# A change to a kernel

A Trainium2 kernel in raw Bass. Each change is traced through the code before it is run; then its result is given, and at the end why.

## The inputs

From the reference program:

~~~python
D_MODEL = 1024
BATCH = 1
SEQ = 256
DEPTH = 1
CHUNK = 64
HEAD_DIM = 64
N_RWKV_HEADS = 8
N_FOX_HEADS = 8
D_RWKV = N_RWKV_HEADS * HEAD_DIM
D_FOX = N_FOX_HEADS * HEAD_DIM
D_MIX = D_RWKV + D_FOX
DECAY_LORA = 64
AAA_LORA = 64
GATE_LORA = 128
R_OFF = 0
K_OFF = D_RWKV
V_OFF = 2 * D_RWKV
WD_OFF = 3 * D_RWKV
AD_OFF = WD_OFF + DECAY_LORA
GD_OFF = AD_OFF + AAA_LORA
RWKV_COLS = GD_OFF + GATE_LORA
FOX_COLS = 4 * D_FOX + N_FOX_HEADS
D_IN = RWKV_COLS + FOX_COLS
Q_BLOCK = 128
N_EXPERTS = 32
TOP_K = 4
D_EXPERT = D_MODEL
SWIGLU_ALPHA = 1.702
SWIGLU_LIMIT = 7.0
EXPERT_BLOCK = 256
NORM_EPS = 1e-6
GN_EPS = 64e-5
N_MOD = 6
kernel_name = 'hybrid_rwkv7_fox_moe_adaln_block'
_drawn_inputs = setup_inputs
def setup_inputs(seed: int = 0):
    key = jax.random.key(seed)
    ks = jax.random.split(key, 32)
    f32 = jnp.float32
    L = DEPTH
    nrm = lambda k, shape, s: jax.random.normal(k, shape, f32) * s
    gain = lambda k, shape: 1.0 + 0.05 * jax.random.normal(k, shape, f32)
    return {
        'x': nrm(ks[0], (BATCH, SEQ, D_MODEL), 1.0),
        'c': nrm(ks[1], (BATCH, D_MODEL), 1.0),
        'w_ada': nrm(ks[2], (L, D_MODEL, N_MOD * D_MODEL), D_MODEL ** -0.5),
        'b_ada': nrm(ks[3], (L, N_MOD * D_MODEL), 0.02),
        'norm1_g': gain(ks[4], (L, D_MODEL)),
        'w_in': nrm(ks[5], (L, D_MODEL, D_IN), D_MODEL ** -0.5),
        'mu_shift': jax.random.uniform(ks[6], (L, RWKV_COLS), f32),
        'w0': jax.random.uniform(ks[7], (L, D_RWKV), f32, -6.0, -1.0),
        'w2': nrm(ks[8], (L, DECAY_LORA, D_RWKV), 0.5 * DECAY_LORA ** -0.5),
        'a0': nrm(ks[9], (L, D_RWKV), 0.5),
        'a2': nrm(ks[10], (L, AAA_LORA, D_RWKV), AAA_LORA ** -0.5),
        'g2': nrm(ks[11], (L, GATE_LORA, D_RWKV), GATE_LORA ** -0.5),
        'k_k': 0.85 + nrm(ks[12], (L, D_RWKV), 0.05),
        'k_a': gain(ks[13], (L, D_RWKV)),
        'r_k': nrm(ks[14], (L, N_RWKV_HEADS, HEAD_DIM), 0.1),
        'gn_w': gain(ks[15], (L, D_RWKV)),
        'gn_b': nrm(ks[16], (L, D_RWKV), 0.02),
        'b_f': jax.random.uniform(ks[17], (L, N_FOX_HEADS), f32, 1.0, 5.0),
        'q_norm_g': gain(ks[18], (L, HEAD_DIM)),
        'k_norm_g': gain(ks[19], (L, HEAD_DIM)),
        'o_norm_g': gain(ks[20], (L, HEAD_DIM)),
        'w_out': nrm(ks[21], (L, D_MIX, D_MODEL), D_MIX ** -0.5),
        'norm2_g': gain(ks[22], (L, D_MODEL)),
        'w_router': nrm(ks[23], (L, D_MODEL, N_EXPERTS), D_MODEL ** -0.5),
        'b_router': nrm(ks[24], (L, N_EXPERTS), 0.01),
        'w_gate_up': nrm(ks[25], (L, N_EXPERTS, D_MODEL, 2 * D_EXPERT), D_MODEL ** -0.5),
        'b_gate_up': nrm(ks[26], (L, N_EXPERTS, 2 * D_EXPERT), 0.02),
        'w_down': nrm(ks[27], (L, N_EXPERTS, D_EXPERT, D_MODEL), D_EXPERT ** -0.5),
        'b_down': nrm(ks[28], (L, N_EXPERTS, D_MODEL), 0.02),
        'final_g': gain(ks[29], (D_MODEL,)),
    }
def setup_inputs(seed=0):
    import zlib
    import numpy as np
    out = dict(_drawn_inputs(seed))
    spreads = {}
    factors = {'gn_w': 2.972,
     'gn_b': 4.077,
     'q_norm_g': 4.365,
     'k_norm_g': 4.3,
     'b_router': 3.106,
     'b_gate_up': 6.822,
     'b_down': 8.0}
    for name, (base, spread) in spreads.items():
        noise = np.random.default_rng([zlib.crc32(name.encode()), seed]).standard_normal(out[name].shape)
        drawn = base * np.exp(spread * noise) if base else spread * noise
        out[name] = jnp.asarray(drawn.astype(out[name].dtype))
    for name, factor in factors.items():
        out[name] = (out[name] * factor).astype(out[name].dtype)
    return out
~~~

## The kernel

This version passes the check below. Parts that the changes do not touch are left out, as marked.

~~~python
import concourse.bass as bass
from concourse import mybir
from contextlib import ExitStack
F32 = mybir.dt.float32
F32R = mybir.dt.float32r
BF16 = mybir.dt.bfloat16
I32 = mybir.dt.int32
I8 = mybir.dt.int8
U32 = mybir.dt.uint32
ALU = mybir.AluOpType
ACT = mybir.ActivationFunctionType
AX = mybir.AxisListType
P = 128
D = 1024
KT = D // P
T = 256
TT = T // P
# ... lines 18 to 24 left out
NE = 32
TOPK = 4
CT = 4
CAP = P // CT
NQ = D // CT
MAXB = T // CAP
TABLES = 7
KSTEPS = 4
NI = NE + T * TOPK // CAP
# ... lines 34 to 40 left out
BLK = 64
# ... lines 42 to 63 left out
def build(nc, x, c, w_ada, b_ada, norm1_g, w_in, mu_shift, w0, w2, a0, a2, g2, k_k, k_a, r_k, gn_w,
# ... lines 65 to 67 left out
    with ctx:
        sems = {}
        def S(name):
            if name not in sems:
                sems[name] = ctx.enter_context(nc.semaphore(name))
            return sems[name]
        def place(name, shape, dt, offset):
            n = {I8: 1, BF16: 2}.get(dt, 4)
            for d in shape[1:]:
                n *= d
            assert offset + n <= nc.sbuf_usable_end, (name, offset + n - nc.sbuf_usable_end)
            return nc.alloc_sbuf_tensor_at(name, list(shape), dt, offset=offset), offset + (n + 31) // 32 * 32
        class Region:
            def __init__(self, offset):
                self.at = offset
            def __call__(self, name, shape, dt=F32):
                t, self.at = place(name, shape, dt, self.at)
                return t
        both = Region((nc.sbuf_base + 63) // 64 * 64)
        raw = both("raw", [P, RING, KT, NC])
        ident = both("ident", [P, P])
        items = both("items", [1, NI + 3], I32)
        n_items = both("n_items", [1, 2], I32)
        last_item = both("last_item", [1, NE], I32)
        first_item = both("first_item", [1, NE + 1], I32)
        hback = place("hback", [P, P], F32, both.at)[0]
        pos = both("pos", [P, TT, NE])
        gates = both("gates", [P, TT, NE])
        slots = both("slots", [P, CAP])
        shT = both("shT", [P, 2, CT])
        base = both.at
        SLOT = 4096
        moe = Region(base + 17 * SLOT)
        aT = moe("aT", [P, 4, 2, CAP])
        gated = moe("gated", [P, 4, 2, CAP])
        sig = gated
        ups = moe("ups", [P, 4, 2, CAP])
        evy = moe("evy", [P, NQ])
        assert moe.at <= base + 18 * SLOT
        moe = Region(base + 18 * SLOT)
        xT = moe("xT", [P, 2, CT, CAP])
# ... lines 109 to 125 stand in the diff
        scat = moe("scat", [P, T])
        onehot = moe("onehot", [P, TT, CAP])
        bias_i = moe("bias_i", [P, 4, 4])
        late = moe.at
        spare = moe("spare", [P, 1])
        ones = moe("ones", [P, P])
        order = place("order", [1, NE], I32, moe.at)[0]
        hsum = moe("hsum", [P, CAP])
        dn2 = [place(f"dn2_{u}", [P, n], F32, base + at * SLOT)[0] for u, at, n in ((0, 19, 4 * D), (2, 25, 2 * D))]
        def at_slot(n, name, shape, dt=F32, off=0):
            return place(name, shape, dt, base + n * SLOT + off)[0]
# ... lines 137 to 191 left out
        LR = place("LR", [P, NU, 4, P], F32, ring_at + 4 * KT * NC * 4)[0]
        t_at = ring_at + SRING * KT * NC * 4
        Td = place("Td", [P, NU, BLK], F32, t_at)[0]
        TdT = place("TdT", [P, NU, BLK], F32, t_at + 4096)[0]
        XT_ = place("XT_", [P, 2, GU8 * BLK], F32, t_at + 12288)[0]
        tail = Region(base + 25 * SLOT)
# ... lines 198 to 207 left out
        csw = tail("csw", [P, KT, CAP])
        selm = tail("selm", [P, 3 * CT])
# ... lines 210 to 222 left out
        assert tail.at <= late, tail.at - late
# ... lines 224 to 232 left out
        shrow = at_slot(9, "shrow", [CT, 2 * P])
# ... lines 234 to 243 left out
        rt = Region(base + 17 * SLOT)
        brt = rt("brt", [P, NE])
        logits = rt("logits", [P, TT, NE + TOPK])
        others = rt("others", [P, TT, NE + TOPK])
        top8 = rt("top8", [P, TT, 8])
        texp = rt("texp", [P, TT, NE])
        tsum = rt("tsum", [P, TT])
        shprod = rt("shprod", [P, KT, NE])
        sel = rt("sel", [P, TT, NE])
        nblk = rt("nblk", [P, NE])
        ends = rt("ends", [P, NE + 1])
        stri = rt("stri", [P, P])
# ... lines 256 to 261 stand in the diff
        shcol = rt("shcol", [P, KT])
        shw = rt("shw", [P, NE])
        rs2 = rt("rs2", [P, 2])
        assert rt.at <= base + 18 * SLOT
        x1q = at_slot(16, "x1q", [P, NC], off=2048)
        gate2 = at_slot(8, "gate2", [P, D])
        yo = at_slot(4, "yo", [P, TT, D])
# ... lines 269 to 308 left out
        def gu_src(e, v):
            return gu_view[bass.ds(e, 1), :, v:v + 1, :].rearrange("e p v n -> (e p) (v n)")
        def gu_half(e, u):
            return gu_view[bass.ds(e, 1), :, u // 2:u // 2 + 1, u % 2 * 2 * D:(u % 2 + 1) * 2 * D].rearrange("e p v n -> (e p) (v n)")
        def dn_src(e, u, n=1):
            return dn_view[bass.ds(e, 1), :, u // 2:u // 2 + 1, u % 2 * 2 * D:(u % 2 + n) * 2 * D].rearrange("e p a n -> (e p) (a n)")
# ... lines 315 to 346 left out
        def pairs(b, at=0):
            return slice(at + b, at + NC, 4)
# ... lines 349 to 356 left out
        def _(sp):
# ... lines 358 to 404 left out
            for u in (7, 4, 5, 6, 2):
                if u == 2:
                    sp.wait_ge(S("gate2_ready"), 1)
                sp.wait_ge(*free[u])
                load_gu_half(sp, 1, u, 1)
            sp.wait_ge(S("items_ready"), 2)
# ... lines 411 to 414 left out
            def expert_at(n):
                return sp.value_load(order[0:1, n], min_val=0, max_val=NE - 1)
# ... lines 417 to 421 left out
            before = sp.value_load(last_item[0:1, 0:1], min_val=0, max_val=NI)
            next_gu(2, before, 0)
            sp.wait_ge(S("items_ready"), TABLES)
            with sp.Fori(1, NE // 2 - 1) as q:
                for p in range(2):
                    n = 2 * q + p
                    before = sp.value_load(last_item[0:1, bass.ds(n - 2, 1)], min_val=0, max_val=NI)
                    next_dn(expert_at(bass.ds(n, 1)), before, p)
                    before = sp.value_load(last_item[0:1, bass.ds(n - 1, 1)], min_val=0, max_val=NI)
                    next_gu(expert_at(bass.ds(n + 1, 1)), before, 1 - p)
            before = sp.value_load(last_item[0:1, NE - 4:NE - 3], min_val=0, max_val=NI)
            next_dn(expert_at(slice(NE - 2, NE - 1)), before, 0)
            before = sp.value_load(last_item[0:1, NE - 3:NE - 2], min_val=0, max_val=NI)
# ... lines 435 to 437 left out
            before = sp.value_load(last_item[0:1, NE - 2:NE - 1], min_val=0, max_val=NI)
# ... lines 439 to 446 left out
        def _(pool):
            made = [0]
            def step(ins):
                made[0] += 1
                ins.then_inc(S("pool_step"), 1)
                pool.wait_ge(S("pool_step"), made[0])
            g = nc.gpsimd
            def keep(t, pattern, base_, mult, op=ALU.is_ge, fill=0.0):
                step(g.affine_select(out=t, in_=t, compare_op=op, fill=fill, base=base_,
                                     pattern=pattern, channel_multiplier=mult))
            step(g.memset(ident[:, :], 0.0))
            keep(ident[:, :], [[-1, P]], 0, 1, ALU.not_equal, 1.0)
            step(g.memset(csw[:, :, :], 0.0))
            step(g.memset(selm[:, :], 0.0))
            g.memset(ones[:, :], 1.0).then_inc(S("consts"), 1)
# ... lines 462 to 468 left out
            keep(causal[:, :], [[-1, P]], 0, 1, ALU.is_ge, -1e30)
            for half in range(2):
                rows = slice(half * HD, half * HD + HD)
                step(g.tensor_copy(hsum[:, half:half + 1], blk[:, half * HD:half * HD + 1]))
                step(g.tensor_copy(identd[rows, :], ident[rows, rows]))
            step(g.memset(hsum[:, 2:CAP], 0.0))
            step(g.tensor_scalar(center[:, :], blk[:, :], -1.0 / HD, None, ALU.mult))
            g.tensor_tensor(center[:, :], center[:, :], ident[:, :], ALU.add).then_inc(S("consts"), 1)
# ... lines 477 to 489 left out
            g.iota(slots[:, :], pattern=[[1, CAP]], base=1, channel_multiplier=0,
                   allow_small_or_imprecise_dtypes=True).then_inc(S("consts"), 1)
# ... lines 492 to 494 left out
            for t in (Td, TdT):
                g.tensor_copy(t[:, :, :], identd[:, :].unsqueeze(1).to_broadcast([P, NU, BLK])).then_inc(S("T_ident"), 1)
# ... lines 497 to 501 left out
            for part in range(4):
                hs = slice(2 * part, 2 * part + 2)
                mask = causal[:, :].unsqueeze(1).to_broadcast([P, 2, P])
# ... lines 505 to 515 left out
            g.memset(zero[:, :], 0.0).then_inc(S("consts"), 1)
# ... lines 517 to 524 left out
            for n, t in enumerate((gate1, scale2)):
                row = (0, 2)[n]
                pool.dma_start(t[:, :], mod_d[row * D:(row + 1) * D].partition_broadcast(P))\
# ... lines 528 to 535 left out
            for q in range(CT):
                half = q // 2
                pool.dma_start(bdn[q * NE:(q + 1) * NE, :], b_down[0][:, half * NC:(half + 1) * NC]).then_inc(S("late2_in"), 16)
            for q in range(CT):
                pool.dma_start(bgu[q * NE:(q + 1) * NE, :], b_gate_up[0][:, q * NC:(q + 1) * NC]).then_inc(S("late2_in"), 16)
            pool.dma_start(gate2[:, :], mod_d[3 * D:4 * D].partition_broadcast(P)).then_inc(S("late2_in"), 16)
            step(g.memset(stri[:, :], 1.0))
            keep(stri[:, :], [[1, P]], -1, -1)
            for q in range(CT):
                rows = slice(q * CAP, (q + 1) * CAP)
                step(g.iota(item_of[rows, :], pattern=[[CAP, 3]], base=-1, channel_multiplier=1,
                            allow_small_or_imprecise_dtypes=True))
                step(g.iota(seat_of[rows, :], pattern=[[0, 1]], base=-4, channel_multiplier=1,
# ... lines 549 to 555 stand in the diff
                for t in range(TT):
                    ins = g.tensor_tensor(gatehot[:, t, :, :], onehot[:, t, :].unsqueeze(1).to_broadcast([P, CT, CAP]),
# ... lines 558 to 567 stand in the diff
        def _(act_e):
            a = nc.scalar
            nrows = 0
            for name, src in (('c', c[0]), ('norm1_g', norm1_g[0]), ('mu_shift', mu_shift[0]), ('w0', w0[0]),
                              ('a0', a0[0]), ('k_k', k_k[0]), ('k_a', k_a[0]), ('gn_w', gn_w[0]),
                              ('gn_b', gn_b[0]), ('b_ada', b_ada[0, 0:2 * D])):
                n = src.shape[0] // P
                act_e.dma_start(rowv[ROW[name]:ROW[name] + n, :], src.rearrange("(r n) -> r n", n=P))\
# ... lines 576 to 781 left out
            a.activation(spare[:, :], ident[:, 0:1], ACT.Exp)
# ... lines 783 to 787 left out
            for half in range(2):
                pair = slice(2 * half, 2 * half + 2)
                i = a.activation(biasT[:, :, :, pair], bT[:, :, :, pair], ACT.Identity, bias=float(half))
            i.then_inc(S("biasT_ready"), 1)
# ... lines 792 to 794 left out
            def take_gu(i):
                act_e.wait_ge(S("gu_mm"), 8 * i + 8)
                act_e.wait_ge(S("turned"), i + 1)
# ... lines 798 to 806 left out
            def sigmoid(i):
                act_e.wait_ge(S("gate_ready"), i + 1)
                a.activation(sig[:, :, :, :], gated[:, :, :, :], ACT.Silu, scale=ALPHA).then_inc(S("sig_ready"), 1)
# ... lines 810 to 814 left out
            def last_slab(e, after):
                act_e.wait_ge(S("items_ready"), TABLES)
                following = act_e.value_load(order[0:1, e], min_val=0, max_val=NE - 1)
                act_e.wait_ge(S("dn_mm"), 4 * after)
                load_dn(act_e, following, 3, 0)
            act_e.wait_ge(S("moe_free"), 1)
            take_xg(0)
            act_e.wait_ge(S("gT_mm"), 1)
            a.activation(gT[:, :], bank[6][:, 0:T], ACT.Copy).then_inc(S("gT_ready"), 1)
            act_e.wait_ge(S("late2_in"), 16 * 10)
            for j in range(CT):
                rows = slice(j * CAP, (j + 1) * CAP)
                i = a.activation(gate2q[rows, :], gate2[rows, j * NQ:(j + 1) * NQ], ACT.Copy, scale=1.0 / ALPHA)
# ... lines 828 to 835 stand in the diff
                    first, e = after, 2 * q + p
                    after = act_e.value_load(first_item[0:1, bass.ds(e + 1, 1)], min_val=1, max_val=NI)
                    with act_e.Fori(first, after) as i:
                        item(i)
                    last_slab(bass.ds(e + 1, 1), after)
            after = act_e.value_load(first_item[0:1, NE - 2:NE - 1], min_val=1, max_val=NI)
            for p in range(2):
                first = after
                after = act_e.value_load(first_item[0:1, NE - 1 + p:NE + p], min_val=1, max_val=NI)
# ... lines 845 to 848 left out
            a.activation(spare[:, :], ident[:, 0:1], ACT.Sqrt)
# ... lines 850 to 864 left out
        def _(dve):
            v = nc.vector
            made = [0]
            def step(ins):
                made[0] += 1
                ins.then_inc(S("dve_step"), 1)
                dve.wait_ge(S("dve_step"), made[0])
            def ts(out_, in_, s1, s2, op0, op1=None):
                return v.tensor_scalar(out_, in_, s1, s2, op0, op1) if op1 is not None \
                    else v.tensor_scalar(out_, in_, s1, None, op0)
            def stt(out_, in0, s, in1, op0, op1):
                return v.scalar_tensor_tensor(out=out_, in0=in0, scalar=s, in1=in1, op0=op0, op1=op1)
# ... lines 877 to 881 left out
            step(ts(colof('q_norm_g'), colof('q_norm_g'), HD ** -0.5, None, ALU.mult))
            dve.wait_ge(S("ss_ready"), TT)
            ts(ss[:, :], ss[:, :], 1.0 / D, NORM_EPS, ALU.mult, ALU.add).then_inc(S("ms_ready"), 1)
            dve.wait_ge(S("rms_ready"), 1)
            step(v.reciprocal(rs[:, :], rs[:, :]))
            for t in range(TT):
                ts(x_sb[:, t, :], x_sb[:, t, :], rs[:, t:t + 1], None, ALU.mult).then_inc(S("xn_ready"), 1)
            dve.wait_ge(S("csig"), 1)
            dve.wait_ge(S("consts"), 2)
            tt(csw[:, :, 0], csil[:, :], colof('c', 0, 8), ALU.mult).then_inc(S("csw_ready"), 1)
            v.tensor_reduce(sumsel[:, :], ident[:, :].rearrange("p (q c) -> p c q", q=CT)[:, 0:NROWS, :], AX.X,
                            ALU.add).then_inc(S("csw_ready"), 1)
            v.tensor_copy(selm[:, CT:2 * CT], ident[:, 0:P:CAP]).then_inc(S("csw_ready"), 1)
            dve.wait_ge(S("csw_ready"), 2)
            v.tensor_copy(hback[:, :].rearrange("p (h c) -> p h c", h=2),
                          sumsel[:, 0:2].unsqueeze(2).to_broadcast([P, 2, HD])).then_inc(S("hback_ready"), 1)
# ... lines 898 to 900 left out
            step(stt(modc[:, 8:16], modc[:, 8:16], 1.0, colof('norm1_g', 0, 8), ALU.add, ALU.mult))
            v.memset(ss[:, :], 0.0).then_inc(S("modc_ready"), 1)
            for k in range(4, KT):
                dve.wait_ge(S("xnT"), k // 2 + 1)
                ts(hT[:, k, :], bank[k // 2][:, (k % 2) * T:(k % 2) * T + T], modc[:, 8 + k:9 + k], modc[:, k:k + 1], ALU.mult, ALU.add)\
                    .then_inc(S("hT_rest"), 1)
            def shift(n, j):
# ... lines 908 to 913 left out
                for t, m in enumerate(tiles):
                    i = stt(dst[:, t, :], dtmp[:, t, :], colof('mu_shift', m), pz[:, m, 1:T + 1],
# ... lines 916 to 918 left out
            def inverse(t, cols, k):
                dve.wait_ge(S("hrms"), k)
                step(v.reciprocal(t[:, 0:cols], t[:, 0:cols]))
                v.memset(spare[:, :], 0.0).then_inc(S("inv_ready"), 1)
            def pairs_of(b):
                return bank[b][:, :].rearrange("p (m t) -> p m t", m=2)
            dve.wait_ge(S("consts"), 3)
            shift(0, 3)
            dve.wait_ge(S("lora_ev"), 2)
            step(ts(logd[:, :, :], logd[:, :, :], -EXPM05, None, ALU.mult))
# ... lines 929 to 936 left out
            tt(d1c, cumc, cumc[:, :, HD - 1:HD].to_broadcast([P, NF * TT, P]), ALU.subtract)\
# ... lines 938 to 943 left out
            tt(dtmp[:, :, P:T], cum[:, :, 0:P], cum[:, :, P - 1:P].to_broadcast([P, NF, P]), ALU.subtract)\
# ... lines 945 to 948 left out
            for m in range(NF):
                i = ts(kk_f[:, m, :], k_f[:, m, :], colof('k_k', m), None, ALU.mult)
# ... lines 951 to 953 left out
            for m in range(NF):
                i = ts(dtmp[:, m, :], a_f[:, m, :], -1.0, colof('k_a', m), ALU.add, ALU.mult)
            step(i)
            step(stt(k_f[:, :, :], dtmp[:, :, :], 1.0, k_f[:, :, :], ALU.add, ALU.mult))
            dve.wait_ge(S("sums_mm"), 1)
            ts(kinv[:, :], bank[2][:, 0:T], 1e-24, None, ALU.max).then_inc(S("hms"), 1)
            shift(2, 0)
            inverse(kinv, T, 1)
            for m in range(NF):
                i = stt(dtmp[:, m, :], r_f[:, m, :], colof('r_k', m), k_f[:, m, :], ALU.mult, ALU.mult)
# ... lines 964 to 976 left out
            stt(nBr[:, :, :, :].rearrange("p m c t -> p (m c t)"), b_f_[:, :, :].rearrange("p m t -> p (m t)"), -1.0,
# ... lines 978 to 986 left out
            stt(nBb[:, :, :], b_f_[:, :, 0:P], -1.0, logd[:, :, P:T], ALU.mult, ALU.mult)\
                .then_inc(S("tm_src"), 1)
            def take_lr(us):
                for u in us:
                    dve.wait_ge(S("lr_mm"), u + 1)
                    b = bank[4 + u % 4][:, :].rearrange("p (a b t) -> p a (b t)", a=2, b=2)
                    v.copy_predicated(LR[:, u, :, :].rearrange("p (a b) t -> p a (b t)", a=2),
                                      lrmask[:, :, :].rearrange("p b t -> p (b t)").unsqueeze(1)
                                      .to_broadcast([P, 2, 2 * P]), b).then_inc(S("lr_ev"), 1)
# ... lines 996 to 1004 left out
            for g in range(2):
                dve.wait_ge(S("nL_T"), g + 1)
                us = slice(8 * g, 8 * g + 8)
                v.copy_predicated(Td[:, us, :], levd[:, 0:1, :].to_broadcast([P, GU8, BLK]),
                                  bank[6 + g][:, :].rearrange("p (u t) -> p u t", u=GU8))
                for half in range(2):
                    rows, other = halves(half)
                    i = v.copy_predicated(TdT[other, us, :], levdT[other, 0:1, :].to_broadcast([HD, GU8, BLK]),
# ... lines 1013 to 1015 left out
            ts(qkinv[:, :], bank[5][:, :], 1.0 / HD, NORM_EPS, ALU.mult, ALU.add).then_inc(S("hms"), 1)
            inverse(qkinv, 2 * T, 2)
            def update(s):
# ... lines 1019 to 1021 left out
                if s < STEPS - 2:
                    v.copy_predicated(Td[:, us, :], levd[:, n:n + 1, :].to_broadcast([P, GU8, BLK]),
                                      bank[6][:, :].rearrange("p (u t) -> p u t", u=GU8))
                    v.copy_predicated(TdT[:, us, :], levdT[:, n:n + 1, :].to_broadcast([P, GU8, BLK]),
# ... lines 1026 to 1029 left out
            def norm_qk(n, name):
                w = pf[:, 4 * n:4 * n + 4, :]
                dve.wait_ge(S("sums_mm"), 9 + 2 * n)
                for t in range(2):
                    i = stt(w[:, t::2, :], w[:, t::2, :], colof(name), pairs_of(2 + t), ALU.mult, ALU.mult)
# ... lines 1035 to 1041 left out
            step(ts(ncum[:, :], fz[:, :], -1.0, None, ALU.mult))
# ... lines 1043 to 1045 left out
            step(stt(fz[:, :], fz[:, :], 0.0, ncum[:, :], ALU.min, ALU.subtract))
            v.tensor_tensor_scan(ncum[:, :], ones[0:NH, 0:1].to_broadcast([NH, T]), fz[:, :], 0.0,
# ... lines 1048 to 1050 left out
            for m in range(NF):
                i = stt(bonus[:, m, :], bonus[:, m, :], colof('gn_b', m), g_f[:, m, :], ALU.add, ALU.mult)
            step(i)
            def weigh(h):
                dve.wait_ge(S("s_mm"), h + 1)
                if h >= 2:
                    dve.wait_ge(S("pr_T"), h - 1)
                p_h = pr[:, h % 2, :]
                b = bank[h % 2]
                dve.wait_ge(S("tiles_ready"), h // 2 + 1)
                tt(p_h[:, 0:P], b[:, 0:P], cumm[:, h, :], ALU.add)
                tt(p_h[:, P:3 * P], b[:, P:3 * P], cumb[:, h, :], ALU.add).then_inc(S("s_ev"), 1)
                dve.wait_ge(S("s_ev"), h + 1)
                v.tensor_reduce(rmax[:, h % 2, 0:1], p_h[:, 0:P], AX.X, ALU.max)
                step(v.tensor_reduce(rmax[:, h % 2, 1:2], p_h[:, P:3 * P], AX.X, ALU.max))
                ts(rmax[:, h % 2, :], rmax[:, h % 2, :], -1.0, None, ALU.mult).then_inc(S("smax"), 1)
            def normalize(h):
# ... lines 1068 to 1070 left out
                ts(p_h[:, 0:P], p_h[:, 0:P], rinv[:, h % 2, 0:1], None, ALU.mult)
                ts(p_h[:, P:3 * P], p_h[:, P:3 * P], rinv[:, h % 2, 1:2], None, ALU.mult)\
                    .then_inc(S("pr_ready"), 1)
            for h in range(4):
                if h:
                    normalize(h - 1)
                weigh(h)
# ... lines 1078 to 1085 left out
            weigh(4)
            update(11)
            dve.wait_ge(S("ogate"), 1)
            step(ts(pf[:, 12:16, :], pf[:, 12:16, :], colof('o_norm_g'), None, ALU.mult))
            normalize(4)
            weigh(5)
# ... lines 1092 to 1095 left out
            weigh(6)
            dve.wait_ge(S("sums_mm"), 13)
            for m in range(NF):
                dve.wait_ge(S("ysq_ready"), m // 2 + 1)
                i = stt(yT[:, m, :], bank[(7, 4)[m // 2]][:, (m % 2) * T:(m % 2) * T + T], colof('gn_w', m), g_f[:, m, :],
# ... lines 1101 to 1104 left out
            ts(yinv[:, :], bank[6][:, 0:T], 1.0 / HD, GN_EPS, ALU.mult, ALU.add).then_inc(S("hms"), 1)
            inverse(yinv, T, 3)
            weigh(7)
# ... lines 1108 to 1119 left out
            ts(oinv[:, :], bank[0][:, 0:T], 1.0 / HD, NORM_EPS, ALU.mult, ALU.add).then_inc(S("hms"), 1)
# ... lines 1121 to 1130 left out
                dve.wait_ge(S("wo_mm"), n + 1)
                step(tt(xtmp[:, :], bank[WO_BANK[n]][:, :], gate1[:, cols], ALU.mult))
                tt(x1[:, t, cols], xtmp[:, :], x1[:, t, cols], ALU.add).then_inc(S("x1_ready"), 1)
                dve.wait_ge(S("x1_ready"), n + 1)
                tt(h2[t][:, cols], x1[:, t, cols], scale2[:, cols], ALU.mult).then_inc(S("h2p_ready"), 1)
                if n < 2:
                    dve.wait_ge(S("opened"), 2)
                    v.tensor_copy(bank[SUM_BANK[n]][:, :], x1[:, t, cols]).then_inc(S("x1_moved"), 1)
# ... lines 1139 to 1144 stand in the diff
            v.tensor_reduce(shw[:, :], shprod[:, :, :].rearrange("p k e -> p e k"), AX.X, ALU.add).then_inc(S("shw_ready"), 1)
            add_mix(1)
            add_mix(2)
            dve.wait_ge(S("ss_ready"), TT + 2)
            step(ts(ss2[:, 0:1], ss2[:, 0:1], 1.0 / D, NORM_EPS, ALU.mult, ALU.add))
            stt(ss2[:, 0:1], ss2[:, 1:2], 1.0 / D, ss2[:, 0:1], ALU.mult, ALU.add).then_inc(S("ms_ready"), 1)
            dve.wait_ge(S("late2_in"), 16 * 10)
            for half in range(2):
# ... lines 1153 to 1165 left out
            step(ts(ss2[:, 2:3], ss2[:, 2:3], 1.0 / D, NORM_EPS, ALU.mult, ALU.add))
            stt(ss2[:, 2:3], ss2[:, 3:4], 1.0 / D, ss2[:, 2:3], ALU.mult, ALU.add).then_inc(S("ms_ready"), 1)
# ... lines 1168 to 1171 left out
            for t in range(TT):
                i = stt(logits[:, t, 0:NE], bank[3][:, t * NE:(t + 1) * NE], rs2[:, t:t + 1], shw[:, :], ALU.mult, ALU.add)
# ... lines 1174 to 1181 left out
            tt(sel[:, :, :], others[:, :, 0:NE], logits[:, :, 0:NE], ALU.not_equal).then_inc(S("sel_ready"), 1)
            tt(texp[:, :, :], logits[:, :, 0:NE], top8[:, :, 0:1].to_broadcast([P, TT, NE]), ALU.subtract)\
                .then_inc(S("tdiff"), 1)
            v.memset(bias_i[:, :, :], 0.0).then_inc(S("moe_free"), 1)
            ranks = bank[2][:, 0:TT * NE].rearrange("p (t e) -> p t e", t=TT)
            dve.wait_ge(S("sel_ready"), 1)
            dve.wait_ge(S("rank_mm"), 1)
            step(stt(pos[:, :, 0:1], ranks[:, :, 0:1], 1.0, sel[:, :, 0:1], ALU.add, ALU.mult))
            for t in range(TT):
                i = ts(onehot[:, t, :], slots[:, :], pos[:, t, 0:1], None, ALU.is_equal)
            i.then_inc(S("onehot_ready"), 1)
            dve.wait_ge(S("texp_ready"), 1)
            step(tt(texp[:, :, :], texp[:, :, :], sel[:, :, :], ALU.mult))
            step(v.tensor_reduce(tsum[:, :], texp[:, :, :], AX.X, ALU.add))
            step(v.reciprocal(tsum[:, :], tsum[:, :]))
            tt(gates[:, :, :], texp[:, :, :], tsum[:, :].unsqueeze(2).to_broadcast([P, TT, NE]), ALU.mult)\
                .then_inc(S("sel_ready"), 1)
            dve.wait_ge(S("rank_mm"), 2)
            step(ts(nblk[:, :], bank[5][:, 2 * NE:3 * NE], 1.0, 15.25, ALU.max, ALU.add))
            step(ts(nblk[:, :], nblk[:, :], 1.0 / CAP, ROUND, ALU.mult, ALU.add))
            step(ts(nblk[:, :], nblk[:, :], -ROUND, None, ALU.add))
# ... lines 1203 to 1208 stand in the diff
            def take_xT(i):
                dve.wait_ge(S("xT_mm"), i + 1)
                tt(xT[:, :, :, :].rearrange("p b q c -> p (b q) c"),
                   bank[3][:, 0:T].rearrange("p (b q c) -> p (b q) c", b=2, q=CT),
# ... lines 1213 to 1254 stand in the diff
                    self.i, self.at = i, {}
                def step(self, name, ins):
                    self.at[name] = len(self.at) + 1
                    ins.then_inc(S("item_step"), 1)
                def wait(self, name):
                    dve.wait_ge(S("item_step"), self.i * K + self.at[name])
            def select(i):
                e_i = dve.value_load(items[0:1, bass.ds(i + 1, 1)], min_val=0, max_val=NE - 1)
                for t in range(TT):
                    ins = ts(onehot[:, t, :], slots[:, :], pos[:, t, bass.ds(e_i, 1)], None, ALU.is_equal)
                ins.then_inc(S("onehot_ready"), 1)
            def pick_tokens(i, body):
                body.step("slots", ts(slots[:, :], slots[:, :], float(CAP), None, ALU.add))
                body.wait("slots")
                dve.wait_ge(S("xg_mm"), i + 1)
                dve.wait_ge(S("gatehot_ready"), i + 1)
                select(i + 1)
            def pick_bias(i, body):
# ... lines 1273 to 1278 stand in the diff
                body.wait("bias")
                body.step("gate", tt(gated[:, :, :, :], turned[:, :, 0:2, :],
                                     bias_i[:, :, 0:2].unsqueeze(3).to_broadcast([P, 4, 2, CAP]), ALU.add))
                body.wait("gate")
                ts(gated[:, :, :, :], gated[:, :, :, :], LIMIT, None, ALU.min).then_inc(S("gate_ready"), 1)
                tt(ups[:, :, :, :], turned[:, :, 2:4, :],
                   bias_i[:, :, 2:4].unsqueeze(3).to_broadcast([P, 4, 2, CAP]), ALU.add).then_inc(S("tr_ev"), 1)
            def act(i, body):
                dve.wait_ge(S("tr_ev"), i + 2)
                body.step("clip", ts(ups[:, :, :, :], ups[:, :, :, :], 1.0 - LIMIT, 1.0 + LIMIT, ALU.max, ALU.min))
                dve.wait_ge(S("sig_ready"), i + 1)
                body.wait("clip")
                if not isinstance(i, int):
                    dve.wait_ge(S("dn_mm"), 4 * i)
                tt(aT[:, :, :, :], sig[:, :, :, :], ups[:, :, :, :], ALU.mult).then_inc(S("aT_ready"), 1)
            def take_y(i):
                dve.wait_ge(S("dn_mm"), 4 * i + 4)
# ... lines 1296 to 1305 stand in the diff
                take_xT(i + 1)
                assert len(body.at) == K
            n_it = dve.value_load(n_items[0:1, 0:1], min_val=0, max_val=NI - NE) + NE
            item(0)
            with dve.Fori(1, n_it) as i:
                item(i)
            take_y(n_it - 1)
            dve.wait_ge(S("end_in"), 16)
            dve.wait_ge(S("scattered"), n_it + 1)
            def mean(t):
                dve.wait_ge(S("ss_ready"), TT + 4 + 2 * t + 2)
                step(ts(ss3[:, 2 * t:2 * t + 1], ss3[:, 2 * t:2 * t + 1], 1.0 / D, NORM_EPS, ALU.mult, ALU.add))
                stt(ss3[:, 2 * t:2 * t + 1], ss3[:, 2 * t + 1:2 * t + 2], 1.0 / D, ss3[:, 2 * t:2 * t + 1], ALU.mult, ALU.add)\
# ... lines 1319 to 1322 left out
            def finish(n):
                t, cols = n // 2, slice(n % 2 * NC, (n % 2 + 1) * NC)
                dve.wait_ge(S("ss_ready"), TT + 5 + n)
                stt(yo[:, t, cols], bank[SUM_BANK[n]][:, :], rs3[:, t:t + 1], fg[:, cols], ALU.mult, ALU.mult)\
# ... lines 1327 to 1336 left out
        def _(pe):
            mm, tr = nc.tensor.matmul, nc.tensor.transpose
            pe.wait_ge(S("consts"), 1)
            pe.wait_ge(S("rows_in"), 16 * NROWDMA)
            tr(bank[5][:, 0:NROW], rowv[:, :], ident[0:NROW, 0:NROW]).then_inc(S("rowsT"), 1)
            def ada_rows(k, rows, b):
                for q in range(CT):
                    i = mm(bank[b][q * CAP:(q + 1) * CAP, :], csw[:, k, :], rows[:, q * NC:(q + 1) * NC],
                           start=k == 0, stop=k == KT - 1)
                i.then_inc(S("ada_used"), 1)
            def turn_x(pair):
                for k in (2 * pair, 2 * pair + 1):
                    for t in range(TT):
                        pe.wait_ge(S("xn_ready"), t + 1)
                        i = tr(bank[k // 2][:, (k % 2) * T + t * P:(k % 2) * T + (t + 1) * P],
                               x_sb[:, t, k * P:(k + 1) * P], ident[:, :])
# ... lines 1353 to 1360 left out
            for s in range(4):
                i = mm(bank[6][:, 4 * s:4 * s + 4], first4[:, s * P:(s + 1) * P], ident[:, 0:P:CAP], start=True, stop=True)
# ... lines 1363 to 1378 left out
            def head_sums(src, b, at=0):
                for m in range(NF):
                    i = mm(bank[b][m * CAP:(m + 1) * CAP, at:at + T], hsum[:, :], src[:, m, :], start=True, stop=True)
                i.then_inc(S("sums_mm"), 1)
            sent = [0]
            def back_heads(src, at, banks, before):
                for half in range(2):
                    for t in range(2):
                        m = 2 * half + t
                        rows = slice(m * CAP, (m + 1) * CAP)
                        i = mm(bank[banks[t]][:, half * T:half * T + T], hback[rows, :], src[rows, at:at + T],
# ... lines 1390 to 1419 left out
            pe.wait_ge(S("consts"), 3)
# ... lines 1421 to 1453 left out
            def turn_tm(n):
# ... lines 1455 to 1458 left out
                for m in range(NF):
                    i = tr(bank[b][:, m * P:(m + 1) * P], src[:, m, :], ident[:, :])
# ... lines 1461 to 1483 left out
            for g in range(2):
                for n in range(GU8):
                    for half in range(2):
                        rows = slice(half * HD, half * HD + HD)
                        i = mm(bank[6 + g][rows, n * BLK:(n + 1) * BLK], LR[rows, GU8 * g + n, 0, rows], ident[rows, rows],
# ... lines 1489 to 1510 left out
            def level_t(s):
# ... lines 1512 to 1514 left out
                for n in range(GU8):
                    u = GU8 * g + n
                    at = slice(n * BLK, (n + 1) * BLK)
                    if whole:
                        for half in range(2):
                            rows, other = halves(half)
                            mm(bank[6][rows, at], TdT[other, u, :], XT_[other, s % 2, at], start=True, stop=True)
                        for half in range(2):
                            other = halves(half)[1]
                            i = mm(bank[7][other, at], XT_[other, s % 2, at], TdT[other, u, :], start=True, stop=True)
                    else:
                        i = mm(bank[7][0:HD, at], XT_[0:HD, s % 2, at], TdT[0:HD, u, :], start=True, stop=True)
# ... lines 1527 to 1567 left out
            def turn_probs(h):
# ... lines 1569 to 1571 left out
                for b in range(3):
                    i = tr(bank[5][:, b * P:(b + 1) * P], pr[:, h % 2, b * P:(b + 1) * P], ident[:, :])
# ... lines 1574 to 1655 left out
            mm(bank[0][0:NROWS, :], selm[:, CT:3 * CT], mid4[:, :], start=True, stop=False)
            mm(bank[0][0:NROWS, :], selm[:, 0:2 * CT], last8[:, :], start=False, stop=False)
            mm(bank[0][0:NROWS, :], ident[0:NROWS, 0:NROWS], brows[:, :], start=False, stop=True).then_inc(S("mod_mm"), 1)
# ... lines 1659 to 1675 left out
            pe.wait_ge(S("consts"), 4)
# ... lines 1677 to 1690 left out
            def turn_h2(t, n):
                pe.wait_ge(S("h2p_ready"), 2 * t + n + 1)
                for k in range(4):
                    i = tr(bank[(0, 1, 6, 2)[2 * t + n]][:, k * P:(k + 1) * P],
                           h2[t][:, pairs(k, n * NC)], ident[:, :])
# ... lines 1696 to 1711 left out
            for b in range(2):
                tr(bank[5][:, 3 * NE + b * CT:3 * NE + (b + 1) * CT], shrow[:, b:2 * P:2], ident[0:CT, 0:CT])
# ... lines 1714 to 1721 left out
            for b in range(4):
                i = tr(bank[6][:, b * P:(b + 1) * P], bgu[:, pairs(b)], ident[:, :])
            i.then_inc(S("bias_T"), 1)
            open_sums((2, 3))
            pe.wait_ge(S("sel_ready"), 1)
            pe.wait_ge(S("consts"), 5)
            mm(bank[2][:, 0:NE], stri[:, :], sel[:, 0, :], start=True, stop=True)
            mm(bank[2][:, NE:2 * NE], ones[:, :], sel[:, 0, :], start=True, stop=False)
            mm(bank[2][:, NE:2 * NE], stri[:, :], sel[:, 1, :], start=False, stop=True)\
                .then_inc(S("rank_mm"), 1)
            mm(bank[5][:, 2 * NE:3 * NE], ones[:, :], sel[:, 0, :], start=True, stop=False)
            mm(bank[5][:, 2 * NE:3 * NE], ones[:, :], sel[:, 1, :], start=False, stop=True).then_inc(S("rank_mm"), 1)
# ... lines 1734 to 1765 left out
            def down(i, p, q):
                pe.wait_ge(S("aT_ready"), i + 1)
                pe.wait_ge(S("y_ev"), i + 1)
                for u in range(4):
                    if u != 1:
                        pe.wait_ge(*dn_landed(u, p, q))
                    for k in (2 * u, 2 * u + 1):
                        for j in range(CT):
                            at = (k % 2) * D + j * NQ
# ... lines 1775 to 1777 left out
            def turn(i):
# ... lines 1779 to 1782 left out
                g.then_inc(S("turned"), 1)
# ... lines 1784 to 1797 left out
            pe.wait_ge(S("moe_free"), 1)
            pe.wait_ge(S("h2_ready"), TT)
            gather(0)
            pe.wait_ge(S("sel_ready"), 2)
            pe.wait_ge(S("biasT_ready"), 1)
# ... lines 1803 to 1808 left out
            pe.wait_ge(S("items_ready"), 1)
# ... lines 1810 to 1833 left out
            pe.wait_ge(S("items_ready"), TABLES)
# ... lines 1835 to 1861 left out
~~~

## The check

Each version is built for the chip and then run in the instruction-level simulator with its race detector on. The run must end, and the outputs must be finite and agree with the reference within bounds. A version can fail by a data race, a semaphore race, a deadlock, NaN or inf, wrong values, a read of memory that it has not written, or a refusal by the build. The simulator fills memory that was never written with NaN and refuses most reads of bytes that still belong to an earlier tile. The race detector takes semaphore waits and drains, with what follows from them, as order. Queue order serves between TensorE's matmuls and transposes, except in the row-tile case below; on another engine it does not order a compute instruction's write after an earlier compute instruction's read, whatever the distance. It also counts as data races, when nothing orders them, two engines on one PSUM bank and 32-partition quadrant, reads included; two matmuls from different row tiles of one tiling mode into one bank and quadrant; and two Pool instructions in which different Q7 cores both read or both write the same 16 partitions, the cores being counted from each operand's start partition. A wait on an engine's compute instruction covers its earlier compute instructions. Most reads of SBUF or PSUM bytes last written under another tensor's name are refused, padding included.

## Change 1, to the kernel above

~~~diff
--- before.py
+++ after.py
@@ -109,17 +109,17 @@
         xg = moe("xg", [P, NQ])
         gatehot = moe("gatehot", [P, TT, CT, CAP])
         gate2q = moe("gate2q", [P, NQ])
-        sort = Region(base + 18 * SLOT + 2048)
+        sort = Region(base + 17 * SLOT)
         key = sort("key", [P, NE])
         rank = sort("rank", [P, NE])
         seat = sort("seat", [P, NE])
+        picked = sort("picked", [P, NE])
         spans = sort("spans", [P, 2, NE])
         hits = sort("hits", [P, 3, NE])
-        sort = Region(base + 17 * SLOT)
-        versus = place("versus", [P, NE, NE], BF16, sort.at)[0]
         until = sort("until", [P, 3, NE])
         column = sort("column", [P, 3, NE])
-        row = sort("row", [P, 3, NE])
+        turned_row = place("turned_row", [P, 3, NE], F32, sort.at - 2 * 384)[0]
+        by_expert = sort("by_expert", [P, 4])
         assert moe.at <= base + 19 * SLOT
         evg = place("evg", [P, NC], F32, base + 16 * SLOT + SLOT // 2)[0]
         moe = Region(base + 27 * SLOT)
@@ -256,6 +256,8 @@
         item_of = rt("item_of", [P, 3])
         seat_of = rt("seat_of", [P, 1])
         found = rt("found", [P, 5])
+        same = rt("same", [P, NE])
+        fixed = rt("fixed", [P, 2])
         biasT = at_slot(16, "biasT", [P, NE, 4, 4])
         xtmp = at_slot(15, "xtmp", [P, NC])
         ss2 = rt("ss2", [P, 4])
@@ -549,7 +551,9 @@
                             allow_small_or_imprecise_dtypes=True))
             g.memset(found[:, :], 0.0).then_inc(S("consts"), 1)
             def weigh(i):
-                e_i = pool.value_load(items[0:1, bass.ds(i + 1, 1)], min_val=0, max_val=NE - 1)
+                e_i = 0
+                if not isinstance(i, int):
+                    e_i = pool.value_load(items[0:1, bass.ds(i + 1, 1)], min_val=0, max_val=NE - 1)
                 pool.wait_ge(S("onehot_ready"), i + 1)
                 if not isinstance(i, int):
                     pool.wait_ge(S("st_mm"), i)
@@ -558,10 +562,11 @@
                                           gates[:, t, bass.ds(e_i, 1)].unsqueeze(2).to_broadcast([P, CT, CAP]),
                                           ALU.mult)
                 ins.then_inc(S("gatehot_ready"), 1)
+            pool.wait_ge(S("moe_free"), 1)
+            pool.wait_ge(S("sel_ready"), 2)
+            weigh(0)
             pool.wait_ge(S("items_ready"), TABLES)
             n_it = pool.value_load(n_items[0:1, 0:1], min_val=0, max_val=NI - NE) + NE
-            pool.wait_ge(S("moe_free"), 1)
-            weigh(0)
             with pool.Fori(1, n_it) as i:
                 weigh(i)
         @block.scalar
@@ -828,8 +833,8 @@
             i.then_inc(S("gate2_ready"), 1)
             act_e.wait_ge(S("init_mm"), 1)
             act_e.wait_ge(S("items_ready"), 1)
-            act_e.wait_ge(S("items_ready"), TABLES)
-            a.activation(sig[:, 0, 0, 0:1], ident[:, 0:1], ACT.Silu)
+            act_e.wait_ge(S("moe_free"), 1)
+            a.activation(spare[:, :], ident[:, 0:1], ACT.Silu)
             with act_e.Fori(0, NE // 2 - 1) as q:
                 after = act_e.value_load(first_item[0:1, bass.ds(2 * q, 1)], min_val=0, max_val=NI)
                 for p in range(2):
@@ -1139,6 +1144,11 @@
             for t in range(TT):
                 v.memset(logits[:, t, NE:], NONE)
             v.memset(ends[:, 0:1], 0.0)
+            dve.wait_ge(S("consts"), 5)
+            step(v.tensor_reduce(same[:, :], ident[:, :].rearrange("p (q c) -> p c q", q=CT), AX.X, ALU.add))
+            step(ts(fixed[:, 0:1], seat_of[:, 0:1], -1.5, None, ALU.is_ge))
+            step(stt(fixed[:, 1:2], fixed[:, 0:1], -1.0, seat_of[:, 0:1], ALU.add, ALU.mult))
+            step(ts(fixed[:, 1:2], fixed[:, 1:2], -1.0, None, ALU.mult))
             add_mix(0)
             dve.wait_ge(S("shift_in"), 16 * 3)
             step(tt(shprod[:, :, :], wr[:, :, :], shcol[:, :].unsqueeze(2).to_broadcast([P, KT, NE]), ALU.mult))
@@ -1203,6 +1213,8 @@
             step(v.tensor_tensor_scan(ends[:, 1:4], ones[:, 0:3], nblk[:, 0:3], 0.0, ALU.mult, ALU.add))
             v.tensor_copy(first_item[:, 0:4], ends[0:1, 0:4]).then_inc(S("items_ready"), 1)
             ts(last_item[:, 0:3], ends[0:1, 1:4], -1.0, None, ALU.add).then_inc(S("items_ready"), 1)
+            v.memset(items[0:1, 1:2], 0)
+            step(ts(items[0:1, 2:3], ends[0:1, 1:2], 1.5, None, ALU.is_lt))
             v.tensor_copy(spans[:, 0, :], slots[:, :])
             step(stt(key[:, :], nblk[:, :], float(NE), slots[:, :], ALU.mult, ALU.add))
             step(ts(key[:, 0:3], slots[:, 0:3], -1.0, -float(NE * NE), ALU.mult, ALU.add))
@@ -1213,42 +1225,6 @@
                    shT[:, :, :].rearrange("p b q -> p (b q)").unsqueeze(2).to_broadcast([P, 2 * CT, CAP]), ALU.add)\
                     .then_inc(S("xT_ready"), 1)
             take_xT(0)
-            step(tt(versus[:, :, :], key[:, :].unsqueeze(1).to_broadcast([P, NE, NE]),
-                    key[:, :].unsqueeze(2).to_broadcast([P, NE, NE]), ALU.is_gt))
-            step(v.tensor_reduce(rank[:, :], versus[:, :, :], AX.X, ALU.add))
-            step(ts(seat[:, :], rank[:, :], 13.5, -29.0, ALU.is_ge, ALU.mult))
-            step(stt(seat[:, :], rank[:, :], 2.0, seat[:, :], ALU.mult, ALU.add))
-            step(ts(seat[:, 0:3], slots[:, 0:3], -5.0, None, ALU.add))
-            step(tt(versus[:, :, :], seat[:, :].unsqueeze(1).to_broadcast([P, NE, NE]),
-                    seat[:, :].unsqueeze(2).to_broadcast([P, NE, NE]), ALU.is_lt))
-            step(tt(versus[:, :, :], versus[:, :, :], nblk[:, :].unsqueeze(1).to_broadcast([P, NE, NE]), ALU.mult))
-            step(v.tensor_reduce(rank[:, :], versus[:, :, :], AX.X, ALU.add))
-            tt(spans[:, 1, :], rank[:, :], nblk[:, :], ALU.add)
-            step(stt(pos[:, :, :], rank[:, :].unsqueeze(1).to_broadcast([P, TT, NE]), float(CAP), ranks, ALU.mult, ALU.add))
-            tt(hits[:, :, :], item_of[:, :].unsqueeze(2).to_broadcast([P, 3, NE]),
-               rank[:, :].unsqueeze(1).to_broadcast([P, 3, NE]), ALU.is_ge)
-            step(tt(until[:, :, :], item_of[:, :].unsqueeze(2).to_broadcast([P, 3, NE]),
-                    spans[:, 1:2, :].to_broadcast([P, 3, NE]), ALU.is_lt))
-            step(tt(hits[:, :, :], hits[:, :, :], until[:, :, :], ALU.mult))
-            tt(until[:, :, :], hits[:, :, :], slots[:, :].unsqueeze(1).to_broadcast([P, 3, NE]), ALU.mult)
-            step(stt(pos[:, :, :], pos[:, :, :], 1.0, sel[:, :, :], ALU.add, ALU.mult))
-            step(v.tensor_reduce(found[:, 0:3], until[:, :, :], AX.X, ALU.add))
-            step(ts(column[:, :, :], found[:, 0:3].unsqueeze(2).to_broadcast([P, 3, NE]), -1.0, 0.0, ALU.add, ALU.max))
-            step(v.transpose(row[:, :, :].rearrange("p c e -> p (c e)"), column[:, :, :].rearrange("p c e -> p (c e)")))
-            v.tensor_copy(items[:, :], row[0:1, :, :].rearrange("p c e -> p (c e)")[:, 0:NI + 3]).then_inc(S("items_ready"), 1)
-            step(ts(key[:, :], seat[:, :], seat_of[:, 0:1], None, ALU.is_equal))
-            step(tt(hits[:, 0:2, :], spans[:, :, :], key[:, :].unsqueeze(1).to_broadcast([P, 2, NE]), ALU.mult))
-            step(v.tensor_reduce(found[:, 3:5], hits[:, 0:2, :], AX.X, ALU.add))
-            step(ts(column[:, 0:2, :], found[:, 3:5].unsqueeze(2).to_broadcast([P, 2, NE]), -1.0, None, ALU.add))
-            step(v.transpose(until[:, 0:2, :].rearrange("p c e -> p (c e)"), column[:, 0:2, :].rearrange("p c e -> p (c e)")))
-            v.tensor_copy(order[:, :], until[0:1, 0, :]).then_inc(S("items_ready"), 1)
-            v.tensor_copy(last_item[:, 3:NE], until[0:1, 1, 3:NE]).then_inc(S("items_ready"), 1)
-            ts(n_items[:, :], until[0:1, 1, NE - 1:NE].to_broadcast([1, 2]), float(1 - NE), None, ALU.add).then_inc(S("items_ready"), 1)
-            ts(first_item[:, 4:NE + 1], until[0:1, 1, 3:NE], 1.0, None, ALU.add).then_inc(S("items_ready"), 1)
-            v.memset(evy[:, :], 0.0).then_inc(S("turned"), 1)
-            dve.wait_ge(S("items_ready"), TABLES)
-            dve.wait_ge(S("biasT_ready"), 1)
-            dve.wait_ge(S("gate2_ready"), 1)
             K = KSTEPS
             class Body:
                 def __init__(self, i):
@@ -1273,6 +1249,51 @@
                 e = dve.value_load(items[0:1, bass.ds(i + 1, 1)], min_val=0, max_val=NE - 1)
                 body.step("bias", v.tensor_copy(bias_i[:, :, :].rearrange("p b j -> p (b j)"),
                                                 biasT[:, bass.ds(e, 1), :, :].rearrange("p e b j -> p (e b j)")))
+            def own(n, row):
+                step(tt(picked[:, :], row, same[:, :], ALU.mult))
+                step(v.tensor_reduce(by_expert[:, n:n + 1], picked[:, :], AX.X, ALU.add))
+            def over_experts(row, n):
+                step(v.tensor_copy(picked[:, :], by_expert[:, n:n + 1].to_broadcast([P, NE])))
+                step(v.transpose(row, picked[:, :]))
+            own(0, key[:, :])
+            step(ts(picked[:, :], key[:, :], by_expert[:, 0:1], None, ALU.is_gt))
+            step(v.tensor_reduce(by_expert[:, 1:2], picked[:, :], AX.X, ALU.add))
+            step(ts(by_expert[:, 2:3], by_expert[:, 1:2], 13.5, -29.0, ALU.is_ge, ALU.mult))
+            step(stt(by_expert[:, 2:3], by_expert[:, 1:2], 2.0, by_expert[:, 2:3], ALU.mult, ALU.add))
+            step(stt(by_expert[:, 2:3], by_expert[:, 2:3], fixed[:, 0:1], fixed[:, 1:2], ALU.mult, ALU.add))
+            over_experts(seat[:, :], 2)
+            step(stt(picked[:, :], seat[:, :], by_expert[:, 2:3], nblk[:, :], ALU.is_lt, ALU.mult))
+            step(v.tensor_reduce(by_expert[:, 3:4], picked[:, :], AX.X, ALU.add))
+            over_experts(rank[:, :], 3)
+            tt(spans[:, 1, :], rank[:, :], nblk[:, :], ALU.add)
+            step(stt(pos[:, :, :], rank[:, :].unsqueeze(1).to_broadcast([P, TT, NE]), float(CAP), ranks, ALU.mult, ALU.add))
+            tt(hits[:, :, :], item_of[:, :].unsqueeze(2).to_broadcast([P, 3, NE]),
+               rank[:, :].unsqueeze(1).to_broadcast([P, 3, NE]), ALU.is_ge)
+            step(tt(until[:, :, :], item_of[:, :].unsqueeze(2).to_broadcast([P, 3, NE]),
+                    spans[:, 1:2, :].to_broadcast([P, 3, NE]), ALU.is_lt))
+            step(stt(pos[:, :, :], pos[:, :, :], 1.0, sel[:, :, :], ALU.add, ALU.mult))
+            dve.wait_ge(S("biasT_ready"), 1)
+            opening = Body(0)
+            pick_tokens(0, opening)
+            pick_bias(0, opening)
+            step(tt(hits[:, :, :], hits[:, :, :], until[:, :, :], ALU.mult))
+            step(tt(until[:, :, :], hits[:, :, :], spans[:, 0:1, :].to_broadcast([P, 3, NE]), ALU.mult))
+            step(v.tensor_reduce(found[:, 0:3], until[:, :, :], AX.X, ALU.add))
+            step(ts(column[:, :, :], found[:, 0:3].unsqueeze(2).to_broadcast([P, 3, NE]), -1.0, 0.0, ALU.add, ALU.max))
+            step(v.transpose(turned_row[:, :, :].rearrange("p c e -> p (c e)"), column[:, :, :].rearrange("p c e -> p (c e)")))
+            v.tensor_copy(items[:, 3:], turned_row[0:1, :, :].rearrange("p c e -> p (c e)")[:, 3:NI + 3]).then_inc(S("items_ready"), 1)
+            step(ts(key[:, :], seat[:, :], seat_of[:, 0:1], None, ALU.is_equal))
+            step(tt(hits[:, 0:2, :], spans[:, :, :], key[:, :].unsqueeze(1).to_broadcast([P, 2, NE]), ALU.mult))
+            step(v.tensor_reduce(found[:, 3:5], hits[:, 0:2, :], AX.X, ALU.add))
+            step(ts(column[:, 0:2, :], found[:, 3:5].unsqueeze(2).to_broadcast([P, 2, NE]), -1.0, None, ALU.add))
+            step(v.transpose(until[:, 0:2, :].rearrange("p c e -> p (c e)"), column[:, 0:2, :].rearrange("p c e -> p (c e)")))
+            v.tensor_copy(order[:, :], until[0:1, 0, :]).then_inc(S("items_ready"), 1)
+            v.tensor_copy(last_item[:, 3:NE], until[0:1, 1, 3:NE]).then_inc(S("items_ready"), 1)
+            ts(n_items[:, :], until[0:1, 1, NE - 1:NE].to_broadcast([1, 2]), float(1 - NE), None, ALU.add).then_inc(S("items_ready"), 1)
+            ts(first_item[:, 4:NE + 1], until[0:1, 1, 3:NE], 1.0, None, ALU.add).then_inc(S("items_ready"), 1)
+            v.memset(evy[:, :], 0.0).then_inc(S("turned"), 1)
+            dve.wait_ge(S("items_ready"), TABLES)
+            dve.wait_ge(S("gate2_ready"), 1)
             turned = bank[2][:, :].rearrange("p (b j c) -> p b j c", b=4, j=4)
             def join(i, body):
                 dve.wait_ge(S("turned"), i + 2)
@@ -1296,10 +1317,10 @@
                 dve.wait_ge(S("scattered"), i + 1)
                 tt(evy[:, :], bank[6][:, 0:NQ], gate2q[:, :], ALU.mult).then_inc(S("y_ev"), 1)
             def item(i):
-                body = Body(i)
-                pick_tokens(i, body)
-                pick_bias(i, body)
+                body = opening if isinstance(i, int) else Body(i)
                 if not isinstance(i, int):
+                    pick_tokens(i, body)
+                    pick_bias(i, body)
                     take_y(i - 1)
                 join(i, body)
                 act(i, body)
~~~

### Trace

1. The diff in order.
 - `sort` moves to `base + 17 * SLOT`; `picked`, `turned_row`, `by_expert` are new; `versus` and `row` go.
 - `same` and `fixed` join `rt`, in the same slot 17.
 - Pool: `weigh(0)` uses a constant expert 0 and runs before the `items_ready` wait.
 - ACT: the `TABLES` wait before the expert loop becomes `moe_free`; the dummy Silu writes `spare`.
 - DVE: a `consts` 5 wait and four set-up steps precede `add_mix(0)`.
 - DVE: `items[1]` and `items[2]` are written early.
 - DVE: the sort is rewritten per partition; `pick_tokens(0)` and `pick_bias(0)` run inside it; `item(0)` reuses `opening`.

2. Layout in slot 17, bytes from its start. `sort`: key 0, rank 128, seat 256, picked 384, spans 512, hits 768, until 1152, column 1536, end 1920. `turned_row` is at 1920 - 768 = 1152, exactly `until`; `by_expert` is 1920 to 1936. `rt`: brt 0, logits 128, others 416, top8 704, texp 768, tsum 1024, shprod 1056, sel 2080, nblk 2336, ends 2464, stri 2624, item_of 3136, seat_of 3168, found 3200, same 3232, fixed 3360, ss2 3392, shcol 3424, shw 3456, rs2 3584, end 3616. This is below 4096. The sort stops at 1936, before `sel` at 2080, so `sel`, `nblk`, `ends` and the later ones survive.

3. Does the first `key` or `spans` write hit a pending read of brt, others, texp or tsum? The last printed readers are the `gates` computation and its feeders. The three `step(ts(nblk...))` lines come after them, and a wait on a DVE instruction covers its earlier ones. ACT's exponent work is covered by `texp_ready`. The spans and key writes follow, so nothing is pending.

4. `until` and `turned_row` share bytes. `until` is last read by `step(v.tensor_reduce(found[:, 0:3], until...))`; the transpose then writes all 96 columns under `turned_row`, and `items[:, 3:]` reads them under that name. The second transpose writes `until[:, 0:2, :]` after several steps, and the later reads are of rows 0 and 1 only. Both the names and the order hold.

5. Ranking values. `same[p, c]` sums `ident[p, 32q + c]`, so it is 1 where c = p mod 32. `own(0, key)` gives each partition the key of its expert, an exact integer. `is_gt` against that scalar and the sum give rank, as the old `versus` did. The seat is 2 * rank, less 29 from rank 14. For experts 0 to 2, `seat_of` is -4, -3, -2: `fixed[0]` = (seat_of >= -1.5) = 0, and `fixed[1]` = -((0 - 1) * seat_of) = seat_of. For the others `fixed` is (1, 0). This equals the old `slots - 5`.

6. `over_experts` broadcasts one column over 32 and transposes. The Trainium skill says the DVE transposes independent 32x32 blocks, so row[p, f] takes the value of partition 32b + f, expert f, in every quadrant. The next `stt` is (seat[f] < own seat) * nblk[f], summed: blocks before expert e. A second turn gives `rank` in the old form. Every reuse of `picked` is stepped. `[P, 1]` scalar operands are legal on this engine by the skill's Vector page.

7. Items. `items[i + 1]` is the expert of item i. Item 0 belongs to expert 0, so 0 is right. Item 1 belongs to expert 1 if `ends[1]` = nblk[0] is 1, else to expert 0; `is_lt` 1.5 gives 1 or 0. The memset precedes a stepped instruction, so both are complete. The rest is `items[:, 3:]`, 64 elements, from columns 3 to 66, also 64. `items[0]` is no longer written; every printed load uses i + 1 with i >= 0, lowest index 1. PE's item lines are left out.

8. `pick_tokens(0)` adds 32 to `slots` in the middle of the sort. Is `slots` read later as 1..32? The old `until` product read it; the new one reads `spans[:, 0:1, :]`, copied beforehand. No later sort line names `slots`. `select(1)` then compares 33..64 with `pos[:, :, items[2]]`, and all of `pos` has been stepped. The two overwrites of `pos` also follow steps that cover the first `onehot`.

9. `select(1)` overwrites `onehot`, read by PE's gather and Pool's `weigh(0)`. It waits `xg_mm` 1 and `gatehot_ready` 1. Can these arrive? Pool needs `moe_free`, `sel_ready` 2 and `onehot_ready` 1, all incremented by DVE before the sort. Had `weigh(0)` stayed behind `TABLES`, DVE would hang, but the line moved. PE prints `gather(0)` before its `items_ready` waits, and ACT's `take_xg(0)` precedes its own. `biasT_ready` is incremented by ACT before those waits also. No cycle is visible.

10. `gatehot` is 18 * SLOT + 2048 to 3072, where the old sort buffers lay; the new sort is no longer there. `gates` is ordered by `sel_ready` 2, its own increment. Pool's two instructions write disjoint t halves from partition 0.

11. Semaphores. `items_ready` still reaches 7: first_item, last_item, items, order, last_item, n_items, first_item. `item_step`: slots 1, bias 2 in the opening; gate 3, clip 4 in `item(0)`; K = 4 holds, and item 1 starts at 5. `item(0)` skips the picks already done, and `take_xT(1)` remains.

12. ACT without the early `TABLES` wait. `first_item[0]` and `[1]` belong to columns 0 to 3, complete at `items_ready` 1. `last_slab` waits `TABLES` before reading `order`, ahead of q = 1. `take_gu(0)` waits `turned` 1, raised by DVE after the sort, and `sigmoid` waits `gate_ready`. The Silu dummy no longer writes `sig`, whose bytes 1024 to 2048 now hold hits, until and column; `spare` is an existing ACT scratch.

13. `evy` at 3072 to 4096 covers item_of, seat_of, found, same and fixed. Its memset comes after the stepped reads of all of them. `gated` and `aT` are written after DVE's wait for `TABLES`, which covers the sort's reads.

14. The new `consts` 5 wait: does Pool's `found` memset depend on something DVE does later? Pool goes through the gate1, scale2, bdn, bgu and gate2 DMAs first; the waits at lines 517 to 535 are left out. DVE needed `late2_in` after `add_mix(2)` already, so only a dependency on DVE's work between the two waits would close a cycle. The printed lines show none. The wait itself orders `ident`, `item_of` and `seat_of` before the new reads.

15. Nothing printed fails. The riskiest new access is the early `select(1)` over `onehot` beside Pool's read, closed by `dve.wait_ge(S("gatehot_ready"), i + 1)` with `weigh(0)` hoisted. The unseen Pool waits before `consts` 5 leave some chance of a hang. The forecast is a pass.

Verdict before the run: it passes the check (chance of passing: 79 in 100).

### Result

The version passed the check. It also gave the right result on a Trainium2 chip.

## Why change 1 passed

A near version failed with a data race:

~~~text
RaceCondition: Single-core race (core 0)
WRITE(hits_73) without proper synchronization with prior op WRITE(gated_61) which is Activation instruction #172, but this WRITE is only synchronized with Activation instructions through #166.
Prior Instruction I-1293 : ACT Activation wait:S[moe_free]>=1 out=[dt.float32@gated_61_set:[[256, 128], [1, 1]]] in=[dt.float32@ident_50_set:[[128, 128], [1, 1]], 0, 1, 0] func=ActivationFunctionType.Silu 
Current Instruction I-2101 : DVE TensorTensor wait:S[dve_step]>=82 out=[dt.float32@hits_73_set:[[96, 128], [1, 96]]] in=[dt.float32@item_of_202_set:[[3, 128], [1, 3], [0, 32]], dt.float32@rank_69_set:[[32, 128], [0, 3], [1, 32]]] op=AluOpType.is_ge 
~~~

From that version to this one:

~~~diff
--- before.py
+++ after.py
@@ -835,5 +835,5 @@
             act_e.wait_ge(S("items_ready"), 1)
             act_e.wait_ge(S("moe_free"), 1)
-            a.activation(sig[:, 0, 0, 0:1], ident[:, 0:1], ACT.Silu)
+            a.activation(spare[:, :], ident[:, 0:1], ACT.Silu)
             with act_e.Fori(0, NE // 2 - 1) as q:
                 after = act_e.value_load(first_item[0:1, bass.ds(2 * q, 1)], min_val=0, max_val=NI)
~~~

The change moves the sort into slot 17 with `sort = Region(base + 17 * SLOT)`, which places `hits` at bytes 768 to 1152 of the slot. `gated`, also named `sig`, covers bytes 1024 to 2048. The change also lets ACT's table-warming Silu run before or beside the sort: it now follows `act_e.wait_ge(S("moe_free"), 1)` instead of the `TABLES` wait.

The near version kept the old target, `sig[:, 0, 0, 0:1]`. That is byte 1024, inside `hits`. The message names exactly this pair. ACT's #172 stands behind `items_ready` 1 and `moe_free`, both of which DVE raises before the sort. DVE's `hits` write, the `is_ge` of `item_of` and `rank`, is ordered only after ACT's #166. Nothing orders the two writes, so the race detector stops the run.

The passing version writes `a.activation(spare[:, :], ident[:, 0:1], ACT.Silu)`. `spare` lies in the region from slot 27, outside the sort, and ACT already used it for the Exp warm-up. In the kernel before the change, the Silu on `sig` stood behind the `TABLES` wait, after the sort's table writes. The hits buffer then lay in slot 18.

The deciding rule is the check's: two engines' accesses to the same bytes, at least one of them a write, need an order from semaphore waits or drains. The byte overlap comes from the code, the pair from the message.

The trace in hindsight. Step 12 decided it. It saw that the Silu leaves `sig`, whose bytes now hold sort buffers, for `spare`, and that is the pair in the near version's message. Step 15 nevertheless ranked `select(1)` over `onehot` as the riskiest access; the near run shows that the Silu was the place that broke.

Recounted: `hits` 768 to 1152, `turned_row` at 1152, `rt` ending at 3616, `items[:, 3:]` with 64 elements, `items_ready` reaching 7, and `item_step` 4 per item.

Step 14 rested on the left-out Pool waits before the fifth `consts` increment. The pass settles that no hang follows there. It also settles step 7's doubt about PE's left-out item lines.

To carry over. When scratch buffers move into bytes shared with a later phase and a wait on another engine is loosened, list every write that this wait held back, dummy table-warming activations included, and compare their bytes with the new layout.
